# A change to a kernel

A Trainium2 kernel in Tile. Each change is traced through the code before it is run; then its result is given, and at the end why.

## The inputs

From the reference program:

~~~python
D_MODEL = 1024
BATCH = 1
SEQ = 512
DEPTH = 1
D_MIX = D_MODEL
N_MIXERS = 4
GROUP_W = D_MIX // N_MIXERS
HEAD_DIM = 64
N_HEADS_G = GROUP_W // HEAD_DIM
SSD_STATE = 128
SSD_CONV = 4
SSD_CHUNK = 128
RWKV_DECAY_LORA = 32
RWKV_A_LORA = 32
RWKV_GATE_LORA = 64
RWKV_GN_EPS = 64e-5
GLA_DK = GROUP_W // 2
GLA_HEAD_K = GLA_DK // N_HEADS_G
GLA_GATE_LORA = 16
GLA_GATE_TAU = 16.0
GLA_CHUNK = 64
MLSTM_CONV = 4
MLSTM_CHUNK = 64
N_EXPERTS = 32
TOP_K = 4
D_EXPERT = D_MODEL
SWIGLU_LIMIT = 7.0
SWIGLU_ALPHA = 1.702
EXPERT_BLOCK = 128
PLE_DIM = 256
DEEPNORM_ALPHA = (2 * DEPTH) ** 0.25
DEEPNORM_BETA = (8 * DEPTH) ** -0.25
LN_EPS = 1e-5
NORM_EPS = 1e-5
SSD_SPLITS = (GROUP_W, GROUP_W, SSD_STATE, SSD_STATE, N_HEADS_G)
RWKV_SPLITS = (GROUP_W, GROUP_W, GROUP_W, RWKV_DECAY_LORA, RWKV_A_LORA, RWKV_GATE_LORA)
GLA_SPLITS = (GLA_DK, GLA_DK, GROUP_W, GLA_GATE_LORA, GROUP_W)
MLSTM_SPLITS = (GROUP_W, GROUP_W, GROUP_W, N_HEADS_G, N_HEADS_G, GROUP_W)
~~~

The reference program's inputs, by name, type and shape:

~~~text
x: float32 [1, 512, 1024]
p: float32 [1, 1, 512, 256]
w_in: float32 [1, 1024, 3484]
w_out: float32 [1, 1024, 1024]
ln1_g: float32 [1, 1024]
ln1_b: float32 [1, 1024]
ssd_conv_w: float32 [1, 4, 512]
ssd_conv_b: float32 [1, 512]
ssd_a_log: float32 [1, 4]
ssd_dt_bias: float32 [1, 4]
ssd_d: float32 [1, 4]
ssd_norm_g: float32 [1, 256]
rwkv_mu: float32 [1, 896]
rwkv_w0: float32 [1, 256]
rwkv_w_up: float32 [1, 32, 256]
rwkv_a0: float32 [1, 256]
rwkv_a_up: float32 [1, 32, 256]
rwkv_g_up: float32 [1, 64, 256]
rwkv_k_k: float32 [1, 256]
rwkv_k_a: float32 [1, 256]
rwkv_r_k: float32 [1, 4, 64]
rwkv_ln_g: float32 [1, 256]
rwkv_ln_b: float32 [1, 256]
gla_gate_up: float32 [1, 16, 128]
gla_gate_b: float32 [1, 128]
gla_norm_g: float32 [1, 256]
mlstm_conv_w: float32 [1, 4, 512]
mlstm_conv_b: float32 [1, 512]
mlstm_i_b: float32 [1, 4]
mlstm_f_b: float32 [1, 4]
mlstm_norm_g: float32 [1, 256]
router_w: float32 [1, 1024, 32]
router_b: float32 [1, 32]
exp_w_gu: float32 [1, 32, 1024, 2048]
exp_b_gu: float32 [1, 32, 2048]
exp_w_down: float32 [1, 32, 1024, 1024]
exp_b_down: float32 [1, 32, 1024]
ple_gate_w: float32 [1, 1024, 1024]
ple_proj: float32 [1, 256, 1024]
ln2_g: float32 [1, 1024]
ln2_b: float32 [1, 1024]
~~~

## The kernel

This version passes the check below. Parts that the changes do not touch are left out, as marked.

~~~python
import math
from contextlib import ExitStack
import concourse.bass as bass
import concourse.tile as tile
from concourse import mybir
from concourse._compat import with_exitstack
F32 = mybir.dt.float32
F32R = mybir.dt.float32r
BF = mybir.dt.bfloat16
I32 = mybir.dt.int32
U32 = mybir.dt.uint32
AF = mybir.ActivationFunctionType
ALU = mybir.AluOpType
PSUM = bass.MemoryType.PSUM
DRAM = bass.MemoryType.DRAM
ALPHA = 2.0 ** 0.25
T = 512
D = 1024
E = 32
NT = 4
KT = 8
C0 = math.exp(-0.5)
SLOTS = {"rb": 14, "xh": 8, "wr": 2, "wh": 2, "wl": 2, "zb": 4, "zc": 7, "yy": 2, "rc": 4, "rd": 6, "mc": 5, "md": 4}
# ... lines 24 to 31 stand in the diff
          "mq0", "mq1", "mk0", "mk1", "gq", "gk"]
BI = {n: i for i, n in enumerate(BLOCKS)}
GROUPS = ["sz", "go", "mv", "gv", "mo"]
GI = {n: i for i, n in enumerate(GROUPS)}
PV = {}
def _pv(name, n):
    PV[name] = (sum(w for _, w in PV.values()), n)
for _n, _w in (("mu", 7), ("w0", 2), ("a0", 2), ("kk", 2), ("ka", 2), ("rk", 2), ("lng", 2), ("lnb", 2),
               ("scw", 16), ("scb", 4), ("ggb", 1), ("mcw", 16), ("mcb", 4)):
    _pv(_n, _w)
NPV = sum(w for _, w in PV.values())
@with_exitstack
def tile_hybrid_trunk(ctx: ExitStack, tc: tile.TileContext, A, out, dbg=None):
    nc = tc.nc
    v, s, g, pe, sy = nc.vector, nc.scalar, nc.gpsimd, nc.tensor, nc.sync
    const = ctx.enter_context(tc.tile_pool(name="const", bufs=1))
    dram = ctx.enter_context(tc.tile_pool(name="dram", bufs=1, space=DRAM))
    ident = const.tile([128, 128], F32, name="ident")
    g.memset(ident, 1.0)
    g.affine_select(out=ident, in_=ident, compare_op=ALU.is_equal, fill=0.0, base=0,
                    pattern=[[-1, 128]], channel_multiplier=1)
    ones = const.tile([128, 128], F32, name="ones")
    v.memset(ones, 1.0)
    tri = const.tile([128, 128], F32, name="tri")
    g.affine_select(out=tri, in_=ones, compare_op=ALU.is_ge, fill=0.0, base=0,
                    pattern=[[1, 128]], channel_multiplier=-1)
    x1d = dram.tile([T, D], F32, name="x1d")
    accd = dram.tile([T, D], F32, name="accd")
    ovt = dram.tile([128, E + 2], F32, name="ovt")
    ove = dram.tile([128, 1], I32, name="ove")
    R = {
        "rankm": const.tile([128, NT, E], F32, name="rankm"),
        "aux": const.tile([128, NT, E, 5], BF, name="aux"),
# ... lines 65 to 72 stand in the diff
        mixers(tc, nc, A, rbp, dram, mix, ctx, ident, ones, tri, x1d, accd, R, dbg)
    if dbg is not None and "acc" not in dbg:
        return
    moe(ctx, tc, nc, A, ident, rbp, R, x1d, accd, ovt, ove, out, dbg)
def _rsqrt(nc, pool, y, x, scale, eps, name):
    v = nc.vector
    z, a = pool.tile(y.shape, F32, name=name + "z"), pool.tile(y.shape, F32, name=name + "a")
    yi = y.bitcast(I32)
    if y.shape[-1] == 1:
        v.tensor_scalar(z, x, -0.5 * scale, -0.5 * eps, op0=ALU.mult, op1=ALU.add)
        v.tensor_scalar(yi, z.bitcast(I32), 1, None, op0=ALU.arith_shift_right)
        v.tensor_scalar(yi, yi, -1.0, 519526879.0, op0=ALU.mult, op1=ALU.add)
        for _ in range(3):
# ... lines 86 to 88 left out
    v.tensor_scalar(z, x, scale, eps, op0=ALU.mult, op1=ALU.add)
    v.tensor_scalar(yi, z.bitcast(I32), 1, None, op0=ALU.arith_shift_right)
    v.tensor_scalar(yi, yi, -1.0, 1597463007.0, op0=ALU.mult, op1=ALU.add)
    for _ in range(3):
# ... lines 93 to 95 left out
def mixers(tc, nc, A, rbp, dram, mix, ctx, ident, ones, tri, x1d, accd, R, dbg):
    v, s, g, pe, sy = nc.vector, nc.scalar, nc.gpsimd, nc.tensor, nc.sync
    mp = mix.enter_context(tc.tile_pool(name="mp", bufs=1))
    wk = mix.enter_context(tc.tile_pool(name="wk", bufs=1))
    wq = mix.enter_context(tc.tile_pool(name="wq", bufs=1))
    early = ExitStack()
    wrp = ctx.enter_context(tc.tile_pool(name="wrp", bufs=1, side="right"))
    wz = early.enter_context(tc.tile_pool(name="wz", bufs=1, side="right"))
    pg = mix.enter_context(tc.tile_pool(name="pg", bufs=1, space=PSUM))
    def tl(tag, shape, name, dtype=F32):
        return {"rb": rbp, "zb": wz, "zc": wz, "rd": wz, "wr": wrp, "yy": wq, "rc": wq, "mc": wq}.get(tag, wk).tile(shape, dtype, name=name, tag=tag, bufs=SLOTS[tag])
    def ps(tag, name):
        return pg.tile([128, 512], F32, name=name, tag=tag, bufs=BANKS[tag])
    def mm(o, l, r, start=True, stop=True, **kw):
# ... lines 110 to 113 left out
    def split(src, shape, name, hi="wh", lo="wl", raw="wr"):
# ... lines 115 to 124 left out
        for _ in range(n):
# ... lines 126 to 130 left out
    x2 = [split(A["xT"][:, 2 * h:2 * h + 2], W2, f"x{h}", "xh", "xh", "zb") for h in range(4)]
# ... lines 132 to 134 left out
    up = mp.tile([128, 256], F32, name="up")
# ... lines 136 to 195 left out
    def finish_tm(name, k, i, y, tag, pt="m"):
# ... lines 197 to 211 left out
        s.activation(dst, p, AF.Copy, scale=omu[:, i:i + 1])
        v.scalar_tensor_tensor(dst[:, 1:], p[:, :511], P("mu", i), dst[:, 1:], op0=ALU.mult, op1=ALU.add)
    HP = [(j, p, slice(64 * p, 64 * p + 64)) for j in range(2) for p in range(2)]
    def rwkv():
# ... lines 216 to 242 left out
        ep, em, eex = tl("rb", W2, "ep"), tl("rb", W2, "em"), sgw
        s.activation(ep, cs, AF.Exp, scale=-C0 / 2)
        s.activation(em, cs, AF.Exp, scale=C0 / 2)
        s.activation(eex, sgw, AF.Exp, scale=-C0 / 2)
# ... lines 247 to 252 left out
        s.activation(rn, rn, AF.Ln, scale=2.0 ** 20)
        s.activation(rn, rn, AF.Exp, scale=-0.5, bias=kb[:, 0:1])
# ... lines 255 to 305 left out
        g.iota(iu, pattern=[[-1, 16], [1, 32]], base=0, channel_multiplier=0)
# ... lines 307 to 315 left out
        for t_, src in zip(td, (Tx, Tn)):
# ... lines 317 to 340 left out
        SP = mp.tile([128, 2, 64], F32, name="SP")
        def turned(c):
            tk = slice(64 * c, 64 * c + 64)
            KT_, VU = tl("rd", [128, 256], "KT"), tl("rd", [128, 4, 64], "VU")
            p_ = ps("o", "kT")
            for j in range(2):
                pe.transpose(p_[:, 128 * j:128 * j + 128], KB[j][:, c].rearrange("p a b -> p (a b)"), ident)
                pe.transpose(p_[0:64, 256 + 128 * j:384 + 128 * j], rv_[:, j, tk], ident)
            s.activation(KT_, p_[:, 0:256], AF.Copy)
            s.activation(VU[0:64].rearrange("p a b -> p (a b)"), p_[0:64, 256:512], AF.Copy)
            return KT_, VU
        ahead = turned(0)
        for c in range(8):
# ... lines 354 to 370 left out
            pu = ps("r", "U")
# ... lines 372 to 384 left out
            for h in range(4):
                mm(pw[0:64, 64 * h:64 * h + 64], G[i][64:128, cc, h, 0], VU[64:128, h], start=False, stop=(h == 3),
                   skip_group_check=True, tile_position=(64, 0))
# ... lines 388 to 421 left out
        s.activation(t, p, AF.Identity, scale=H(w, 4 * i + 3), bias=H(b, i))
# ... lines 423 to 479 left out
        s.activation(ge, ge, AF.Exp, scale=-1.0)
# ... lines 481 to 484 left out
        s.activation(eq, ge, AF.Exp, scale=1.0 / 16)
        s.activation(ge, ge, AF.Exp, scale=-1.0 / 16)
        Z["la"], Z["ge"], Z["eq"] = la, ge, eq
    def wide(src, name, tag="mc"):
# ... lines 489 to 576 left out
    def mlstm():
        mq, mk, vm = Z["mq"], Z["mk"], Z["mv"]
        csp, Gr, one, nm = (tl("rc", [128, 512], n) for n in ("csp", "Gr", "one", "nm"))
# ... lines 580 to 582 left out
        v.tensor_tensor_scan(nm, one, Gr, 0.0, op0=ALU.mult, op1=ALU.max)
# ... lines 584 to 628 left out
    def gla():
# ... lines 630 to 642 left out
        g.tensor_tensor(c64(kd), c64(ki), elast.to_broadcast([128, 8, 64]), op=ALU.mult)
# ... lines 644 to 651 left out
        for c in range(7):
            i, cp = c // 2, c % 2
            r = slice(64 * cp, 64 * cp + 64)
            for h in range(4):
                mm(pc[cp][32 * h:32 * h + 32, 64 * i:64 * i + 64], kdt[r, i, 32 * h:32 * h + 32],
# ... lines 657 to 661 left out
        for c in range(NT):
            tk = slice(128 * c, 128 * c + 128)
            p = ps("m", "ga")
            for i in range(2):
                mm(p[:, 256 * i:256 * i + 256], ki[:, tk], qb[i][:, :, tk])
            at = tl("mc", [128, 4, 128], "at")
            v.tensor_tensor(at, p.rearrange("p (h t) -> p h t", h=4), mbd[:, None].to_broadcast([128, 4, 128]),
                            op=ALU.mult)
            po = ps("m", "go")
            for h in range(4):
                mm(po[:, 64 * h:64 * h + 64], at[:, h], vg[:, c, 64 * h:64 * h + 64], start=(h == 0), stop=(h == 3),
                   skip_group_check=True)
            for cp in range(2):
# ... lines 675 to 677 left out
                for h in range(4):
                    mm(po[64 * cp:64 * cp + 64, 64 * h:64 * h + 64], qb[h // 2][:, h % 2, t64], gs[:, 2 * c + cp],
                       start=False, skip_group_check=True)
# ... lines 681 to 683 left out
            gr = mp.tile([128, 2, 4], F32, name=f"grs{c}")
            s.activation(sq, po[:, 0:256], AF.Square)
            v.tensor_reduce(gr[:, 0], h64_(sq), axis=mybir.AxisListType.X, op=ALU.add)
            rsqrt(gr[:, 1], gr[:, 0], 1.0 / 64, 1e-5, f"gr{c}")
            v.tensor_tensor(h64_(y), h64_(po[:, 0:256]), gr[:, 1, :, None].to_broadcast([128, 4, 64]), op=ALU.mult)
            g.tensor_mul(y, y, Z["go"][:, c])
        finish_tm("y_gla", 4, NT - 1, y, "xh")
    def biases():
# ... lines 692 to 699 stand in the diff
        v.tensor_copy(trib, tri)
        v.tensor_copy(onb, ones)
        for i in range(NT):
            g.memset(R["auxi"][:, i, 0:1], 128.0 * i - EMPTY)
# ... lines 704 to 709 stand in the diff
            for q in range(3):
                sy.dma_start(b0[32 * q:32 * q + 32], A["bias"][:, cc])
            s.activation(bb, b0, AF.Copy)
            for n in (64, 32):
                g.tensor_sub(b0[0:n], b0[0:n], bb[0:n])
                s.activation(bb[0:n], b0[0:n], AF.Copy)
            sy.dma_start(R["biasd"][:, cc], bb)
    late = dbg is None or "x1" in dbg or "acc" in dbg
    xt, L = [], {}
    def residual():
        for n in ("ln1_g", "ln1_b"):
            L[n] = tl("xh", [128, D], n)
            sy.dma_start(L[n], A[n].to_broadcast([128, D]))
        L["rw"] = tl("mc", [128, KT, E], "rw")
        sy.dma_start(L["rw"], A["rw"])
        L["lgt"] = tl("md", [128, NT, E], "lgt")
        L["rb"] = mp.tile([128, E], F32, name="rb")
        sy.dma_start(L["rb"], A["rb"].to_broadcast([128, E]))
        lnT = mp.tile([128, 2, KT], F32, name="lnT")
        sy.dma_start(lnT, A["lnT"])
        L["rwg"] = tl("md", [128, KT, E], "rwg")
        g.tensor_tensor(L["rwg"], L["rw"], lnT[:, 0, :, None].to_broadcast([128, KT, E]), op=ALU.mult)
        p = ps("m", "fold")
        for k in range(KT):
            mm(p[:, 0:E], lnT[:, 1, k:k + 1].to_broadcast([128, 128]), L["rw"][:, k], start=(k == 0), stop=(k == KT - 1))
        for k in range(KT):
            mm(p[:, E:2 * E], ones, L["rwg"][:, k], start=(k == 0), stop=(k == KT - 1))
        L["rs"] = mp.tile([128, E], F32, name="rsum")
        v.tensor_add(L["rb"], L["rb"], p[:, 0:E])
        s.activation(L["rs"], p[:, E:2 * E], AF.Copy)
        for i in range(NT):
            xt.append(tl("xh", [128, D], f"xt{i}"))
            sy.dma_start(xt[i], A["xt"][:, i])
            s.activation(xt[i], xt[i], AF.Copy, scale=ALPHA)
    def mixed(p, i, kq, w, first, last):
# ... lines 745 to 758 left out
    def raw(look=False):
        n = R["n"]
        if n < len(seq) + OPT["ex"]:
            tag = (seq[:-2] + ["pp"] * OPT["ex"] + seq[-2:])[n]
        else:
            tag = seq[(n - OPT["ex"]) % len(seq)]
# ... lines 765 to 768 left out
        return R["pools"][tag].tile([128, D], F32, name="w", tag=tag, bufs=room[tag])
    def ahead(n):
        for _ in range(n):
            R["taken"].append(raw(look=True))
            w = raw()
            sy.dma_start(w, A["we"][0, len(R["pre"])])
            R["pre"].append(w)
    R["pre"], R["raw"], R["n"], R["at"], R["taken"] = [], raw, 0, {}, []
    R["peek"] = lambda: raw(look=True)
    def outproj():
        for h in range(2):
            banks = {}
            for n, kqs in enumerate(((2, 1), (0,))):
                w = [wout(h, kq) for kq in kqs]
                ahead(OPT["pf"].get((n, h), 0))
                for i in reversed(range(NT)):
                    if n == 0:
                        banks[i] = ps("pr"[i % 2], "mix")
                    for kq, u in zip(kqs, w):
                        mixed(banks[i], i, kq, u, kq == 2, kq == 0 and not (h == 1 and OPT["hold"]))
                    if n == 1 and not (h == 1 and OPT["hold"]):
                        added(banks[i], i, h)
        return banks
    mx = R["mx"]
    mi = mp.tile([128, NT, 8], U32, name="mi")
    st = mp.tile([128, NT, 2], F32, name="st")
    ag = mp.tile([128, NT, 2], F32, name="ag")
# ... lines 796 to 802 stand in the diff
                p = banks[i]
                mixed(p, i, 3, w3[h], False, True)
            else:
                p = ps("m" if OPT["hold"] else "pr"[(i + h) % 2], "mix")
                mixed(p, i, 3, w3[h], True, True)
            added(p, i, h, st[:, i, h:h + 1])
        v.tensor_scalar(ag[:, i, 0:1], st[:, i, 0:1], st[:, i, 1:2], -1.0 / D, op0=ALU.add, op1=ALU.mult)
        s.activation(mp.tile([128, D], BF, name="dev", tag="SS"), xt[i], AF.Square, bias=ag[:, i, 0:1], accum_out=ag[:, i, 1:2])
        rsqrt(rs[:, i, 0:1], ag[:, i, 1:2], 1.0 / D, 1e-5, f"ln{i}")
    def apply1(i):
        for h in range(2):
            y, hs = xt[i][:, 512 * h:512 * h + 512], slice(512 * h, 512 * h + 512)
            ln = OPT["lnt"][i][h]
# ... lines 816 to 818 left out
            else:
                if ln == "a":
                    v.tensor_mul(rs[:, i, 1:2], ag[:, i, 0:1], rs[:, i, 0:1])
                    s.activation(y, y, AF.Identity, scale=rs[:, i, 0:1], bias=rs[:, i, 1:2])
# ... lines 823 to 826 left out
        L["x", i] = (s if OPT["xq"] else sy).dma_start(x1d[128 * i:128 * i + 128], xt[i]).ins
        if i and OPT["aq"] == 0:
            (s if OPT["xq"] else sy).dma_start(accd[128 * i:128 * i + 128], xt[i])
        if dbg is not None and "acc" not in dbg:
            sy.dma_start(dbg["x1"][128 * i:128 * i + 128], xt[i])
    def router(i):
        lgt, oh = L["lgt"], R["oh"]
        xT = tl("xh", [128, KT, 128], "xT")
        for h in range(2):
            p = ps("m", "x1T")
            for k in range(4):
                pe.transpose(p[:, 128 * k:128 * k + 128], xt[i][:, 512 * h + 128 * k:512 * h + 128 * k + 128], ident)
            s.activation(flat(xT[:, 4 * h:4 * h + 4]), p, AF.Copy)
# ... lines 840 to 848 left out
        with nc.allow_low_precision(reason="sums of one 1 and three 0"):
# ... lines 850 to 861 left out
    def qk():
        for nm, i in (("mq", 0), ("mk", 2)):
            Z[nm] = tl("rb", W2, nm)
            for j in range(2):
                conv(f"{nm}{j}", "mcw", "mcb", i + j, Z[nm][:, j])
    def mvs():
        Z["mv"] = mp.tile([128, NT, 4, 65], F32, name="mv")
        g.memset(Z["mv"][:, :, :, 64:65], 1.0)
        for i, p in enumerate(projt("mv")):
            s.activation(Z["mv"][:, i, :, 0:64], h64_(p), AF.Copy)
    todo = {"S": small, "A": xs, "B": bc, "Z": lambda: group("sz", "silu"), "D": ssd, "I": biases, "g": go,
            "v": lambda: group("gv", "value"), "L": gla, "q": qk, "m": mvs, "o": lambda: group("mo", "tanh", "rb"),
            "M": mlstm}
    for c in OPT["order"]:
        todo[c]()
    early.close()
    R["bp"] = ctx.enter_context(tc.tile_pool(name="bp", bufs=1, side="right"))
    R["bias"] = R["bp"].tile([96, 3 * D], BF, name="bias")
    R["ring2"] = ctx.enter_context(tc.tile_pool(name="ring2", bufs=RING2, side="right"))
    R["pools"] = {"rb": rbp, "wr": wrp, "r2": R["ring2"]}
    if late:
# ... lines 883 to 885 left out
        ahead(OPT["pf"].get(3, 0))
        sy.dma_start(R["bias"], R["biasd"])
    if not late:
        return
    for i in reversed(range(NT)):
        norm1(i)
        if OPT["ap"] == 1 and i < NT - 1:
            apply1(i + 1)
        router(i)
        if OPT["ap"] == 0:
            apply1(i)
    for i in {0: (), 1: (0,), 2: (3, 2, 1, 0), 3: (0, 3, 2, 1)}[OPT["ap"]]:
        apply1(i)
    if OPT["aq"] >= 2:
# ... lines 900 to 919 stand in the diff
    dp = ctx.enter_context(tc.tile_pool(name="dp", bufs=2))
    R["pools"]["r3"] = ctx.enter_context(tc.tile_pool(name="ring3", bufs=RING3))
    tp = ctx.enter_context(tc.tile_pool(name="tp", bufs=1))
    R["pools"]["pp"] = tp
    ppt = []
# ... lines 925 to 974 stand in the diff
        for q in range(2):
            g.tensor_copy(R["aux"][:, :, :, q], R["auxi"][:, :, q:q + 1].to_broadcast([128, NT, E]))
        for q in range(2, 5):
            v.tensor_copy(R["aux"][:, :, :, q], gw)
# ... lines 979 to 997 stand in the diff
            return True
        tag, n = R["peek"]()
        old = waits.get((tag, n))
# ... lines 1001 to 1007 stand in the diff
    srcs = []
# ... lines 1009 to 1015 stand in the diff
        waits[tag, n] = i
    def pump():
        while len(ring) < len(srcs) and unit(None, srcs[len(ring)]):
            pass
    for i in range(len(srcs)):
        kept[i] = False
    def used(i):
        kept[i] = True
        pump()
    def turned(sources, name):
        p = bank("tr", "tr")
        out = []
        for n, src in enumerate(sources):
# ... lines 1029 to 1053 stand in the diff
                used(base(e) + 2 * k + 1)
    def down(p, e, hT, ks, last):
        m = None
        for k in ks:
            for c in range(4):
                w = ring[base(e) + 16 + k][:, 256 * c:256 * c + 256]
                m = ordered(pe.matmul(p[32 * c:32 * c + 32, 0:256], hT[:, k % 2, 32 * (k // 2):32 * (k // 2) + 32], w,
                                      start=False, stop=(k == KT - 1), tile_position=(0, 32 * c)))
            if last:
                used(base(e) + 16 + k)
        return m
    def swiglu(p):
        a, b, c = (dp.tile([128, 256], F32, name=n, tag=n, bufs=AB) for n in "abc")
        v.tensor_scalar(a, p[:, 0:256], 7.0, None, op0=ALU.min)
        s.activation(c, a, AF.Sigmoid, scale=1.702)
        v.tensor_scalar(b, p[:, 256:512], 7.0, -7.0, op0=ALU.min, op1=ALU.max)
        v.scalar_tensor_tensor(b, b, 1.0, a, op0=ALU.add, op1=ALU.mult)
        v.tensor_mul(b, b, c)
# ... lines 1072 to 1079 stand in the diff
        at = base(OPT["em"]) - 3
        pT, *pw = ring[at:at + 3]
        for i in range(NT):
            ppt.append(tp.tile([128, D], F32, name=f"pp{i}", tag="pp", bufs=NT))
            tk = slice(128 * i, 128 * i + 128)
            for h in range(2):
                p = bank("gu", "emb")
                n = slice(512 * h, 512 * h + 512)
                for k in range(2):
                    ordered(pe.matmul(p, pT[:, 512 * k:512 * k + 512][:, tk], pw[k][:, n], start=(k == 0), stop=(k == 1)))
                s.activation(ppt[i][:, n], p, AF.Copy)
        for i in range(3):
# ... lines 1092 to 1099 stand in the diff
        v.tensor_tensor_scan(f2(pos), on, f2(fl), 0.0, op0=ALU.mult, op1=ALU.add)
        tot = ep.tile([128, 1], I32, name="otot")
        v.tensor_copy(tot, pos[:, 3, E - 1:E])
        v.tensor_scalar(pos, pos, R["row"], -1.0, op0=ALU.subtract, op1=ALU.add)
        v.scalar_tensor_tensor(M, pos, 0.0, fl, op0=ALU.is_equal, op1=ALU.mult)
        tab = ep.tile([128, E + 2], F32, name="otab")
        v.tensor_add(tab[:, 0:E], M[:, 0], M[:, 1])
# ... lines 1107 to 1116 stand in the diff
        sy.dma_start(ovt, tab)
        sy.dma_start(ove, ei)
        row = ep.tile([1, 128], I32, name="orow")
        sy.dma_start(row, ove.rearrange("p o -> o p"))
        return tot, row
    def overflow(then):
        with tc.tile_pool(name="ov", bufs=1) as ov:
            n = nc.values_load(tot[0:1, 0:1], min_val=0, max_val=24)
            with tc.For_i(0, n, 1) as j:
                e = nc.values_load(row[0:1, bass.ds(j, 1)], engines=[mybir.EngineType.SP], min_val=0, max_val=E - 1)
                tab = ov.tile([128, E + 2], F32, name="tab")
                sy.dma_start(tab, ovt[bass.ds(j, 1)].to_broadcast([128, E + 2]))
                w32 = ov.tile([128, NT, E], F32, name="w32")
                rk = ov.tile([128, NT, 4], F32, name="rk")
                oneh = tab[:, None, 0:E].to_broadcast([128, NT, E])
                v.tensor_tensor(w32, R["rankm"], oneh, op=ALU.mult)
                v.tensor_reduce(rk[:, :, 0], w32, axis=mybir.AxisListType.X, op=ALU.add)
                v.tensor_scalar(rk[:, :, 0], rk[:, :, 0], tab[:, E:E + 1], None, op0=ALU.subtract)
                for q in range(3):
                    v.tensor_tensor(w32, R["aux"][:, :, :, 2 + q], oneh, op=ALU.mult)
                    v.tensor_reduce(rk[:, :, 1 + q], w32, axis=mybir.AxisListType.X, op=ALU.add)
                ax = ov.tile([128, NT, 5], BF, name="ax")
                v.tensor_copy(ax[:, :, 0:2], R["auxi"])
                v.tensor_copy(ax[:, :, 2:5], rk[:, :, 1:4])
                pt = ov.tile([128, NT, 128], BF, name="pt")
                p = bank("tr", "tr")
                for i in range(NT):
                    v.tensor_scalar(pt[:, i], R["iota"], rk[:, i, 0:1], None, op0=ALU.is_equal)
                    pe.matmul(p[:, 0:5], pt[:, i], ax[:, i], start=(i == 0), stop=(i == NT - 1))
                d = ov.tile([128, 8], F32, name="d")
                gi_ = ov.tile([128, 1], I32, name="gi")
                v.tensor_copy(d[:, 0:5], p[:, 0:5])
                v.scalar_tensor_tensor(gi_, d[:, 0:1], EMPTY, d[:, 1:2], op0=ALU.add, op1=ALU.add)
                v.tensor_add(d[:, 3:4], d[:, 2:3], d[:, 3:4])
                v.tensor_add(d[:, 3:4], d[:, 3:4], d[:, 4:5])
                def big(name):
                    return ring2.tile([128, D], F32, name=name, tag="r2", bufs=RING2)
                x = big("x")
                g.memset(x, 0.0)
                g.indirect_dma_start(out=x, out_offset=None, in_=x1d,
                                     in_offset=bass.IndirectOffsetOnAxis(ap=gi_, axis=0),
                                     bounds_check=T - 1, oob_is_err=False)
                def turn_(src, n, name):
                    t = big(name).rearrange("p (k t) -> p k t", t=128)
                    for h in range(n // 4):
                        p = bank("tr", "tr")
                        for k in range(4):
                            pe.transpose(p[:, 128 * k:128 * k + 128], src[:, 512 * h + 128 * k:512 * h + 128 * k + 128],
                                         ident)
                        v.tensor_copy(t[:, 4 * h:4 * h + 4].rearrange("p a b -> p (a b)"), p)
                    return t
                def product(ps, xT, units, view, o):
                    for k in range(KT):
                        wt = big("wt")
                        sy.dma_start(wt[:, None], A["we"][bass.ds(e, 1), units[k]].rearrange("o p n -> p o n"))
                        for i in range(2):
                            pe.matmul(ps[i], xT[:, k], view(wt, i), start=(k == 0), stop=(k == KT - 1))
                    bb = big("bb")
                    sy.dma_start(bb, A["bias"][bass.ds(e, 1), o:o + D].to_broadcast([128, D]))
# ... lines 1176 to 1181 left out
                xT = turn_(x, KT, "xT")
                act = big("act")
                for h in range(2):
                    ps = [bank("gu", f"gu{i}") for i in range(2)]
                    gl = product(ps, xT, range(h, 16, 2), gl_, D * h)
# ... lines 1187 to 1189 left out
                    s.activation(hs_, a, AF.Sigmoid, scale=1.702)
                    v.tensor_scalar(b, b, 7.0, -7.0, op0=ALU.min, op1=ALU.max)
                    v.scalar_tensor_tensor(b, b, 1.0, a, op0=ALU.add, op1=ALU.mult)
                    v.tensor_mul(hs_, hs_, b)
                hT = turn_(act, KT, "hT")
                ps = [bank("dn", f"dn{i}") for i in range(2)]
                y = product(ps, hT, range(16, 24), dn_, 2 * D)
                v.tensor_scalar(y, y, d[:, 3:4], None, op0=ALU.mult)
                g.indirect_dma_start(out=accd, out_offset=bass.IndirectOffsetOnAxis(ap=gi_, axis=0),
                                     in_=y, in_offset=None, compute_op=ALU.add, bounds_check=T - 1, oob_is_err=False)
                then()
# ... lines 1201 to 1251 stand in the diff
        turn[0] += 1
        w = ring2.tile([128, D], F32, name="w", tag="r2", bufs=RING2)
        q.dma_start(w, src)
        hi, lo = (pools[i][0].tile([128, D], F32R, name=x, tag=pools[i][1], bufs=pools[i][2]) for i, x in enumerate(("wh", "wl")))
        s.activation(hi, w, AF.Copy)
        (g if turn[0] % 8 in OPT['pt'] else v).tensor_sub(lo, w, hi.bitcast(F32))
        return hi, lo
    r3 = R["pools"]["r3"]
    def transposed(src):
        hi, lo = (r3.tile([128, KT, 128], F32R, name="h" + x, tag="r3", bufs=RING3) for x in "hl")
        for h in range(2):
            p = bank("tr", "tr")
            for k in range(4):
                pe.transpose(p[:, 128 * k:128 * k + 128], src[:, 512 * h + 128 * k:512 * h + 128 * k + 128], ident)
            p = p.rearrange("p (k t) -> p k t", t=128)
            s.activation(hi[:, 4 * h:4 * h + 4], p, AF.Copy, scale=ALPHA)
            v.scalar_tensor_tensor(lo[:, 4 * h:4 * h + 4], p, ALPHA, hi[:, 4 * h:4 * h + 4].bitcast(F32), op0=ALU.mult,
                                   op1=ALU.subtract)
        return hi, lo
    with tc.issue_after(last), tc.issue_after(put_):
        wg = [weights(A["pgw"][k], ((rbp, "rb", SLOTS["rb"]),) * 2 if k < SLOTS["rb"] // 2 else ((r3, "r3", RING3),) * 2,
                      q=sy if k < OPT["wk"] else g) for k in range(KT)]
    tl = ctx.enter_context(tc.tile_pool(name="tl", bufs=1))
    l2 = []
    def finish():
        hs = []
        for i in range(NT):
            hs.append(ring2.tile([128, D], F32, name=f"h{i}", tag="r2", bufs=RING2))
            for n in (slice(0, 512), slice(512, D)):
                hl = sy.dma_start(hs[i][:, n], accd[128 * i:128 * i + 128, n]).ins
            if dbg is not None and "acc" in dbg:
                sy.dma_start(dbg["acc"][128 * i:128 * i + 128], hs[i])
        if not l2:
            l2.extend(xp.tile([128, D], F32, name=n, tag=f"xg{i}") for i, n in enumerate(("l2g", "l2b")))
            for t_, n in zip(l2, ("ln2_g", "ln2_b")):
                with tc.issue_after(hl):
                    sy.dma_start(t_, A[n].to_broadcast([128, D]))
        for i in range(NT):
            hT = transposed(hs[i])
# ... lines 1291 to 1323 left out
def _lay_out(inp, experts=True):
# ... lines 1325 to 1369 left out
    if experts:
        gu = a["exp_w_gu"][0].reshape(E, KT, 128, 2, 2, 2, 256).transpose(0, 1, 4, 2, 5, 3, 6).reshape(E, 16, 128, D)
# ... lines 1372 to 1376 left out
def kernel(**inputs):
# ... lines 1378 to 1383 left out
    arrays, A = {}, {}
    for name, a in _lay_out({n: inputs[n] for n in _INS}).items():
        arrays[f"in_{name}_dram"] = a
        A[name] = nc.dram_tensor(f"in_{name}_dram", a.shape, _mybir.dt.from_np(a.dtype), kind="ExternalInput").ap()
    outs = []
    for i, (shape, dtype) in enumerate(_OUTS):
        dt = _mybir.dt.from_np(_np.dtype(dtype))
        outs.append(nc.dram_tensor(f"out_{i}_dram", shape, dt, kind="ExternalOutput").ap())
# ... lines 1392 to 1395 left out
~~~

## The check

Each version is built for the chip and then run in the instruction-level simulator with its race detector on. The run must end, and the outputs must be finite and agree with the reference within bounds. A version can fail by a data race, a semaphore race, a deadlock, NaN or inf, wrong values, a read of memory that it has not written, or a refusal by the build. The simulator fills memory that was never written with NaN and refuses most reads of bytes that still belong to an earlier tile. Tile gives a tile its slot at its first write; tiles of one tag take their slots in the order in which the code first writes them, while other ready work may be reordered; a deadlock over slots is found when the kernel is built.

## Change 1, to the kernel above

~~~diff
--- before.py
+++ after.py
@@ -24,8 +24,10 @@
 BANKS = {"r": 2, "o": 1, "p": 2, "m": 3}
 RING2 = 8
 RING3, XG, AB = 8, 2, 2
-CAP = 96
-NS = CAP // 32
+NS = 3
+BIG = 18
+TURN = [0, 1] + sorted(range(2, 32), key=lambda r: (r - 1.5) / (BIG - 2) if r < BIG else (r - BIG + 0.7) / (32 - BIG))
+GROUPS_OF = [NS if r < BIG else NS - 1 for r in range(32)]
 OPT = {"conv": ("sx0",), "lnt": ("vv","va","aa","va"), "lov": ("zb",), "pl": (0,5,8,13,16,21), "pt": (), "em": 20, "wk": 6, "ml": 0, "hold": 0, "gm": (0,), "pe": 0, "order": "SABZDIgvLqmoM", "wm": (10,8,0), "bn": (), "ad": (), "rb": (2,0,3), "pf": {(0,1):15}, "ex": 4, "xq": 1, "aq": 1,  "ap": 2, "t1": (8,8), "pa": 1,  "op": ((2,1),(0,))}
 EMPTY = 4096.0
 BLOCKS = ["lora", "rk0", "rk1", "rr0", "rr1", "rv0", "rv1", "small", "sx0", "sx1", "sB", "sC",
@@ -65,8 +67,9 @@
         "cnt": const.tile([128, E], F32, name="cnt"),
         "biasd": dram.tile([96, 3 * D], BF, name="biasd"),
         "sel": const.tile([96, E], BF, name="sel"),
-        "iota": const.tile([128, 128], BF, name="iota"), "iota3": const.tile([128, NS, 4, 32], BF, name="iota3"),
-        "row": const.tile([128, 1], F32, name="row"), "auxi": const.tile([128, NT, 2], BF, name="auxi"), "mx": const.tile([128, NT, 8], F32, name="mx"), "oh": const.tile([128, NT, 4, E], BF, name="oh"),
+        "iota": const.tile([128, 128], BF, name="iota"), "iotas": {NS: const.tile([128, 4, 32 * NS], BF, name="iotas")},
+        "row": const.tile([128, 1], F32, name="row"), "own": const.tile([96, 1], F32, name="own"),
+        "e32": const.tile([128, E], F32, name="e32"), "onb": const.tile([128, 128], BF, name="onb"), "trib": const.tile([128, 128], BF, name="trib"), "auxi": const.tile([128, NT, 2], BF, name="auxi"), "mx": const.tile([128, NT, 8], F32, name="mx"), "oh": const.tile([128, NT, 4, E], BF, name="oh"),
     }
     rbp = ctx.enter_context(tc.tile_pool(name="rbp", bufs=1, side="right"))
     with ExitStack() as mix:
@@ -692,8 +695,7 @@
         it = tl("md", [128, 128], "it", I32)
         g.iota(it, pattern=[[1, 128]], base=1, channel_multiplier=0)
         v.tensor_copy(R["iota"], it)
-        for c in range(4):
-            v.tensor_copy(R["iota3"][:, :, c], R["iota"][:, 0:CAP].rearrange("p (s t) -> p s t", t=32))
+        v.tensor_copy(R["iotas"][NS], R["iota"][:, None, 0:32 * NS].to_broadcast([128, 4, 32 * NS]))
         v.tensor_scalar(i32f, it[:, 0:E], -1.0, None, op0=ALU.add)
         g.iota(it[:, 0:1], pattern=[[1, 1]], base=0, channel_multiplier=1)
         v.tensor_copy(R["row"], it[:, 0:1])
@@ -704,6 +706,8 @@
         g.tensor_copy(R["auxi"][:, :, 1:2], R["row"][:, :, None].to_broadcast([128, NT, 1]))
         for q in range(3):
             v.tensor_copy(R["sel"][32 * q:32 * q + 32], ident[32 * q:32 * q + 32, 32 * q:32 * q + 32])
+            v.tensor_scalar(R["own"][32 * q:32 * q + 32], R["row"][32 * q:32 * q + 32], 32.0 * q, None, op0=ALU.subtract)
+        v.tensor_copy(R["e32"], i32f)
         for c in range(6):
             cc = slice(512 * c, 512 * c + 512)
             b0, bb = tl("mc", [96, 512], "b0"), tl("md", [96, 512], "bb", BF)
@@ -796,7 +800,7 @@
     rs = mp.tile([128, NT, 2], F32, name="rs")
     mskb = mp.tile([128, NT, E], BF, name="mskb")
     i32f = mp.tile([128, E], F32, name="i32f")
-    trib, onb = mp.tile([128, 128], BF, name="trib"), mp.tile([128, 128], BF, name="onb")
+    trib, onb = R["trib"], R["onb"]
     def norm1(i):
         for h in range(2):
             if h == 1 and OPT["hold"]:
@@ -900,20 +904,23 @@
         with tc.issue_after(L["x", 0]):
             for i in reversed(range(OPT["aq"] - 2, NT)):
                 s.dma_start(accd[128 * i:128 * i + 128], xt[i])
-    p = ps("r", "rank")
+    ranked(nc, R, ps("r", "rank"), mskb)
+def ranked(nc, R, p, mskb, order=lambda m: m):
+    mm = lambda o, l, r, start, stop: order(nc.tensor.matmul(o, l, r, start=start, stop=stop))
+    onb, trib = R["onb"], R["trib"]
     for i in range(NT):
         for k in range(i):
             mm(p[:, E * i:E * i + E], onb, mskb[:, k], start=(k == 0), stop=False)
         mm(p[:, E * i:E * i + E], trib, mskb[:, i], start=(i == 0), stop=True)
     for k in range(NT):
         mm(p[:, 128:128 + E], onb, mskb[:, k], start=(k == 0), stop=(k == NT - 1))
-    v.tensor_tensor(R["rankm"].rearrange("p a b -> p (a b)"), p[:, 0:NT * E], mskb.rearrange("p a b -> p (a b)"), op=ALU.mult)
-    v.tensor_copy(R["cnt"], p[:, 128:128 + E])
+    nc.vector.tensor_tensor(R["rankm"].rearrange("p a b -> p (a b)"), p[:, 0:NT * E], mskb.rearrange("p a b -> p (a b)"), op=ALU.mult)
+    nc.vector.tensor_copy(R["cnt"], p[:, 128:128 + E])
 def moe(ctx, tc, nc, A, ident, rbp, R, x1d, accd, ovt, ove, out, dbg):
     v, s, g, pe, sy = nc.vector, nc.scalar, nc.gpsimd, nc.tensor, nc.sync
     ring2, bias = R["ring2"], R["bias"]
     xp = ctx.enter_context(tc.tile_pool(name="xp", bufs=1))
-    xg = [xp.tile([128, NS, 256], F32, name=f"xg{i}", tag=f"xg{i}") for i in range(XG)]
+    xg = [xp.tile([128, D], F32, name=f"xg{i}", tag=f"xg{i}") for i in range(XG)]
     g.memset(xg[0], 0.0)
     ep = ctx.enter_context(tc.tile_pool(name="ep", bufs=1))
     hp = ctx.enter_context(tc.tile_pool(name="hp", bufs=1))
@@ -925,50 +932,95 @@
     pp = ctx.enter_context(tc.tile_pool(name="pp", bufs=1, space=PSUM))
     def bank(tag, name):
         return pp.tile([128, 512], F32, name=name, tag=tag, bufs={"tr": 2, "gu": 3, "dn": 3}[tag])
-    x1q, accq = (t.rearrange("t (c n) -> (t c) n", c=4) for t in (x1d, accd))
+    accq = accd.rearrange("t (c n) -> (t c) n", c=4)
+    ixt = ep.tile([96, E], I32, name="ixt")
     ixs = ep.tile([128, E, NS], I32, name="ixs")
     gate = ep.tile([128, E, NS], F32, name="gate")
     off = ep.tile([128, 1], F32, name="off")
     for c in range(4):
         g.memset(off[32 * c:32 * c + 32], 4 * EMPTY + c)
     def onehots(e, pool):
-        pt = pool.tile([128, NT, NS, 128], BF, name="pt")
+        n = GROUPS_OF[e]
+        pt = pool.tile([128, NT, 128 * NS], BF, name="pt")
         for i in range(NT):
-            v.tensor_scalar(pt[:, i].rearrange("p s c -> p (s c)"), R["iota3"].rearrange("p s c t -> p (s c t)"),
+            v.tensor_scalar(pt[:, i, 0:128 * n], R["iotas"][n].rearrange("p c t -> p (c t)"),
                             R["rankm"][:, i, e:e + 1], None, op0=ALU.is_equal)
         return pt
-    def place(e, src):
-        t = dp.tile([128, NS], F32, name="tok")
-        v.tensor_add(t, src[:, :, 0], src[:, :, 1])
-        return v.tensor_scalar(ixs[:, e], t, 4.0, off, op0=ALU.mult, op1=ALU.add)
-    def picked(pt, rhs, n):
+    def picked(e, pt, rhs, n, tokens, quarters):
         p = bank("tr", "tr")
-        m = None
-        for s_ in range(NS):
+        ns, m = GROUPS_OF[e], None
+        if quarters:
+            for s_ in range(ns):
+                for i in range(NT):
+                    m = ordered(pe.matmul(p[:, 8 * s_:8 * s_ + n], pt[:, i, s_:128 * ns:ns], rhs(i), start=(s_ == 0 and i == 0),
+                                          stop=(s_ == ns - 1 and i == NT - 1), skip_group_check=True))
+        x = None
+        if tokens:
             for i in range(NT):
-                m = ordered(pe.matmul(p[:, 8 * s_:8 * s_ + n], pt[:, i, s_], rhs(i), start=(s_ == 0 and i == 0),
-                                      stop=(s_ == NS - 1 and i == NT - 1), skip_group_check=True))
-        d = dp.tile([128, NS, 5], F32, name="d")
-        v.tensor_copy(d[:, :, 0:n], p[:, 0:8 * NS].rearrange("p (a b) -> p a b", b=8)[:, :, 0:n])
-        return m, d
+                m = ordered(pe.matmul(p[0:32 * ns, 32:34], pt[:, i, 0:32 * ns], rhs(i)[:, 0:2], start=(not quarters and i == 0),
+                                      stop=(i == NT - 1), skip_group_check=True))
+            t = dp.tile([96, 1], F32, name="tokn")
+            v.tensor_scalar(t[0:32 * ns], p[0:32 * ns, 33:34], EMPTY, None, op0=ALU.add)
+            x = v.tensor_tensor(ixt[0:32 * ns, e:e + 1], p[0:32 * ns, 32:33], t[0:32 * ns], op=ALU.add)
+        if quarters:
+            d = dp.tile([128, NS, 5], F32, name="d")
+            v.tensor_copy(d[:, 0:ns, 0:n], p[:, 0:8 * ns].rearrange("p (a b) -> p a b", b=8)[:, :, 0:n])
+            t = dp.tile([128, NS], F32, name="tok")
+            v.tensor_add(t[:, 0:ns], d[:, 0:ns, 0], d[:, 0:ns, 1])
+            v.tensor_scalar(ixs[:, e, 0:ns], t[:, 0:ns], 4.0, off, op0=ALU.mult, op1=ALU.add)
+            t = dp.tile([128, NS], F32, name="gsum")
+            v.tensor_add(t[:, 0:ns], d[:, 0:ns, 2], d[:, 0:ns, 3])
+            v.tensor_add(gate[:, e, 0:ns], t[:, 0:ns], d[:, 0:ns, 4])
+        return m, x
     state = {"pin": False}
     def ordered(m):
         if state["pin"]:
             tc.keep_in_program_order(m)
         return m
     def first():
-        m, d = picked(onehots(0, ep), lambda i: R["auxi"][:, i], 2)
-        x = place(0, d)
+        m, x = picked(0, onehots(0, dp), lambda i: R["auxi"][:, i], 2, True, False)
         return m.ins, x.ins, load(0)
+    eid, eii = ep.tile([128, E], F32, name="eid"), ep.tile([128, E], I32, name="eii")
+    sel2, marks = ep.tile([96, E], BF, name="sel2"), ep.tile([128, NT, E], BF, name="marks")
+    def listed():
+        n = 32 * (NS - 1)
+        R["iotas"][NS - 1] = ep.tile([128, 4, n], BF, name="iotas2")
+        g.tensor_copy(R["iotas"][NS - 1], R["iota"][:, None, 0:n].to_broadcast([128, 4, n]))
+        e32, add = R["e32"], dict(axis=mybir.AxisListType.X, op=ALU.add)
+        row = lambda t: t[:, None].to_broadcast([128, E, E])
+        col = lambda t: t[:, :, None].to_broadcast([128, E, E])
+        R["oh2"] = ep.tile([128, NT, 4, E], BF, name="oh2")
+        key, pos, pk = (ep.tile([128, n], F32, name=x) for n, x in ((E, "key"), (E, "pos"), (4 * NT, "pk")))
+        v.scalar_tensor_tensor(key, R["cnt"], 32.0, e32, op0=ALU.mult, op1=ALU.subtract)
+        for e in range(2):
+            v.memset(key[:, e:e + 1], 1e6 - 1e5 * e)
+        big = lambda: dp.tile([128, E, E], BF, name="big", bufs=1)
+        t = big()
+        v.tensor_tensor(t, row(key), col(key), op=ALU.is_gt)
+        v.tensor_reduce(pos, t, **add)
+        oh = R["oh"].rearrange("p i a e -> p (i a) e")
+        t = big()[:, 0:4 * NT]
+        v.tensor_tensor(t, oh, pos[:, None].to_broadcast([128, 4 * NT, E]), op=ALU.mult)
+        v.tensor_reduce(pk, t, **add)
+        v.tensor_tensor(R["oh2"].rearrange("p i a e -> p (i a) e"), e32[:, None].to_broadcast([128, 4 * NT, E]),
+                        pk[:, :, None].to_broadcast([128, 4 * NT, E]), op=ALU.is_equal)
+        with nc.allow_low_precision(reason="sums of one 1 and three 0"):
+            v.tensor_reduce(marks, R["oh2"].rearrange("p i a e -> p i e a"), **add)
+        t = big()
+        v.tensor_tensor(t, row(pos), col(e32), op=ALU.is_equal)
+        v.tensor_tensor(t, t, row(e32), op=ALU.mult)
+        v.tensor_reduce(eid, t, **add)
+        v.tensor_copy(eii, eid)
+        return v.tensor_scalar(sel2, eid[0:96], R["own"], None, op0=ALU.is_equal)
     def gates():
-        mx, oh = R["mx"], R["oh"]
+        mx, oh = R["mx"], R["oh2"]
         gt, gs = ep.tile([128, NT, 4], F32, name="gt"), ep.tile([128, NT], F32, name="gs")
         v.tensor_tensor(gt, mx[:, :, 0:4], mx[:, :, 0:1].to_broadcast([128, NT, 4]), op=ALU.subtract)
         s.activation(gt, gt, AF.Exp)
         v.tensor_reduce(gs, gt, axis=mybir.AxisListType.X, op=ALU.add)
         v.reciprocal(gs, gs)
         v.scalar_tensor_tensor(gt, gt, 1.0 / ALPHA, gs[:, :, None].to_broadcast([128, NT, 4]), op0=ALU.mult, op1=ALU.mult)
-        og = dp.tile([128, NT, 4, E], F32, name="og", bufs=1)
+        og = dp.tile([128, NT, 4, E], F32, name="big", bufs=1)
         v.tensor_tensor(og, oh, gt[:, :, :, None].to_broadcast([128, NT, 4, E]), op=ALU.mult)
         gw = ep.tile([128, NT, E], F32, name="gw")
         v.tensor_reduce(gw, og.rearrange("p t a e -> p t e a"), axis=mybir.AxisListType.X, op=ALU.add)
@@ -979,19 +1031,13 @@
             if q < 4:
                 v.tensor_sub(gw, gw, R["aux"][:, :, :, q])
     def dispatch(e):
-        _, d = picked(onehots(e, dp), lambda i: R["aux"][:, i, e], 5)
-        if e:
-            place(e, d)
-        t = dp.tile([128, NS], F32, name="gsum")
-        v.tensor_add(t, d[:, :, 2], d[:, :, 3])
-        v.tensor_add(gate[:, e], t, d[:, :, 4])
+        picked(e, onehots(e, dp), lambda i: R["aux"][:, i, e], 5, e > 0, True)
     def load(e):
-        for s_ in range(NS):
-            last = g.indirect_dma_start(out=xg[e % XG][:, s_], out_offset=None, in_=x1q,
-                                        in_offset=bass.IndirectOffsetOnAxis(ap=ixs[:, e, s_:s_ + 1], axis=0),
-                                        bounds_check=4 * T - 1, oob_is_err=False).ins
-        return last
-    ring, kept, waits = [], {}, {}
+        n = 32 * GROUPS_OF[e]
+        return g.indirect_dma_start(out=xg[TURN.index(e) % XG][0:n], out_offset=None, in_=x1d,
+                                    in_offset=bass.IndirectOffsetOnAxis(ap=ixt[0:n, e:e + 1], axis=0),
+                                    bounds_check=T - 1, oob_is_err=False).ins
+    ring, kept, waits, place = [], {}, {}, {}
     def unit(tag_of, src):
         if R["pre"]:
             ring.append(R["pre"].pop(0))
@@ -1001,7 +1047,13 @@
         if old is not None and not kept[old]:
             return False
         w = R["raw"]()
-        sy.dma_start(w, src)
+        if isinstance(src, tuple):
+            j, u = src
+            if j not in place:
+                place[j] = nc.values_load(eii[0:1, TURN[j]:TURN[j] + 1], engines=[mybir.EngineType.SP], min_val=0, max_val=E - 1)
+            sy.dma_start(w[:, None], A["we"][bass.ds(place[j], 1), u].rearrange("o p n -> p o n"))
+        else:
+            sy.dma_start(w, src)
         waits[tag, n] = len(ring)
         ring.append(w)
         return True
@@ -1009,7 +1061,7 @@
     for e in range(E):
         if e == OPT["em"]:
             srcs += [A["pT"], A["pproj"][0], A["pproj"][1]]
-        srcs += [A["we"][e, u] for u in range(24)]
+        srcs += [A["we"][e, u] if e < 2 else (e, u) for u in range(24)]
     base = lambda e: 24 * e + (3 if e >= OPT["em"] else 0)
     npre = len(R["pre"])
     for i, (tag, n) in enumerate(R["taken"]):
@@ -1029,25 +1081,33 @@
             for j in range(2):
                 ordered(pe.transpose(p[:, 256 * n + 128 * j:256 * n + 128 * j + 128], src[:, 128 * j:128 * j + 128], ident))
         for n, nm in enumerate(name):
-            t = hp.tile([128, 2, 128], F32, name=nm, tag=nm[0], bufs=2 * NS)
+            t = hp.tile([128, 2, 128], F32, name=nm, tag="h", bufs=2 * NS)
             s.activation(t.rearrange("p a b -> p (a b)"), p[:, 256 * n:256 * n + 256], AF.Copy)
             out.append(t)
         return out
-    def xq(e, s_):
-        return xg[e % XG][:, s_]
+    def tokens(j):
+        n = 32 * GROUPS_OF[TURN[j]]
+        t = hp.tile([128, KT, 96], F32, name="x", tag="x", bufs=2)
+        for h in range(2):
+            p = bank("tr", "tr")
+            for k in range(4):
+                c = 512 * h + 128 * k
+                ordered(pe.transpose(p[:, n * k:n * k + n], xg[j % XG][0:n, c:c + 128], ident[0:n, 0:n]))
+            s.activation(t[:, 4 * h:4 * h + 4, 0:n], p[:, 0:4 * n].rearrange("p (k n) -> p k n", k=4), AF.Copy)
+        return t
     def opened(e, tag, o, w):
         p = bank(tag, tag)
-        sel = R["sel"][:, e:e + 1].to_broadcast([96, 32])
+        sel = (R["sel"] if e < 2 else sel2)[:, TURN[e]:TURN[e] + 1].to_broadcast([96, 32])
         for c in range(4):
             with tc.issue_after(mm0) if e == 0 else ExitStack():
                 ordered(pe.matmul(p[32 * c:32 * c + 32, 0:w], sel, bias[:, o + w * c:o + w * c + w], start=True, stop=False,
                                   tile_position=(0, 32 * c)))
         return p
-    def up(p, e, xT, ks, last):
+    def up(p, e, xT, g_, ks, last):
         for k in ks:
             for c in range(4):
                 w = ring[base(e) + 2 * k + c // 2][:, 512 * (c % 2):512 * (c % 2) + 512]
-                ordered(pe.matmul(p[32 * c:32 * c + 32], xT[:, k % 2, 32 * (k // 2):32 * (k // 2) + 32], w,
+                ordered(pe.matmul(p[32 * c:32 * c + 32], xT[:, k, g_:32 * GROUPS_OF[TURN[e]]:GROUPS_OF[TURN[e]]], w,
                                   start=False, stop=(k == KT - 1), tile_position=(0, 32 * c)))
             if last:
                 used(base(e) + 2 * k)
@@ -1072,8 +1132,9 @@
         return b
     def put(e, s_, p):
         y = dp.tile([128, 256], F32, name="y", bufs=4)
-        last = s.activation(y, p[:, 0:256], AF.Copy, scale=gate[:, e, s_:s_ + 1]).ins
-        return last, g.indirect_dma_start(out=accq, out_offset=bass.IndirectOffsetOnAxis(ap=ixs[:, e, s_:s_ + 1], axis=0),
+        r = TURN[e]
+        last = s.activation(y, p[:, 0:256], AF.Copy, scale=gate[:, r, s_:s_ + 1]).ins
+        return last, g.indirect_dma_start(out=accq, out_offset=bass.IndirectOffsetOnAxis(ap=ixs[:, r, s_:s_ + 1], axis=0),
                                           in_=y, in_offset=None, compute_op=ALU.add, bounds_check=4 * T - 1,
                                           oob_is_err=False).ins
     def embed():
@@ -1092,8 +1153,12 @@
             used(at + i)
     def blocks():
         fl, pos, M = (ep.tile([128, 4, E], F32, name=n) for n in ("ofl", "opos", "oM"))
+        cap, over = (ep.tile([128, E], F32, name=n) for n in ("ocap", "over"))
+        v.memset(cap[:, 0:BIG], 32.0 * NS)
+        v.memset(cap[:, BIG:E], 32.0 * NS - 32)
+        v.tensor_sub(over, R["cnt"], cap)
         for b in range(4):
-            v.tensor_scalar(fl[:, b], R["cnt"], 128.0 * b + CAP, None, op0=ALU.is_gt)
+            v.tensor_scalar(fl[:, b], over, 128.0 * b, None, op0=ALU.is_gt)
         f2 = lambda t: t.rearrange("p a b -> p (a b)")
         on = ep.tile([128, 4 * E], F32, name="oon")
         v.memset(on, 1.0)
@@ -1107,10 +1172,10 @@
         for b in range(2, 4):
             v.tensor_add(tab[:, 0:E], tab[:, 0:E], M[:, b])
         for b in range(4):
-            v.tensor_scalar(M[:, b], M[:, b], 128.0 * b + CAP, None, op0=ALU.mult)
+            v.scalar_tensor_tensor(M[:, b], cap, 128.0 * b, M[:, b], op0=ALU.add, op1=ALU.mult)
         v.tensor_reduce(tab[:, E:E + 1], f2(M), axis=mybir.AxisListType.X, op=ALU.add)
-        idx = ep.tile([128, E], F32, name="oidx")
-        v.scalar_tensor_tensor(idx, R["iota"][:, 0:E], -1.0, tab[:, 0:E], op0=ALU.add, op1=ALU.mult)
+        idx = M[:, 0]
+        v.tensor_mul(idx, eid, tab[:, 0:E])
         v.tensor_reduce(tab[:, E + 1:E + 2], idx, axis=mybir.AxisListType.X, op=ALU.add)
         ei = ep.tile([128, 1], I32, name="oei")
         v.tensor_copy(ei, tab[:, E + 1:E + 2])
@@ -1201,51 +1266,56 @@
     mm0, ix0, ld0 = first()
     pump()
     state["pin"] = True
-    xT = turned([xq(0, 0), xq(0, 1)], ["x0", "x1"]) + turned([xq(0, 2)], ["x2"])
+    xT = tokens(0)
     with tc.issue_after(ix0), tc.issue_after(ld0):
-        n = T if OPT["aq"] == 1 else 128 if OPT["aq"] == 0 else 128 * (OPT["aq"] - 2)
-        if n:
-            g.dma_start(accd[0:n], x1d[0:n])
+        g.dma_start(accd, x1d)
         for t in xg[1:]:
             g.memset(t, 0.0)
-        gates()
-    for e in range(E):
-        more = e + 1 < E
-        pu = opened(e, "gu", 0, 512)
-        up(pu, e, xT[0], range(KT), False)
-        h0 = swiglu(pu)
-        pu = opened(e, "gu", 0, 512)
-        up(pu, e, xT[1], range(KT), False)
-        h1 = swiglu(pu)
-        if e == 0:
-            dispatch(0)
-            dispatch(1)
-            load(1)
+        listed()
+    for j in range(E):
+        r, more = TURN[j], j + 1 < E
+        ns = GROUPS_OF[r]
+        act, hT, nxt = [], [], None
+        def upper(g_):
+            pu = opened(j, "gu", 0, 512)
+            last = g_ == ns - 1
+            if last:
+                up(pu, j, xT, g_, range(4), True)
+                hT.extend(turned(act, ["h"] * len(act)))
+                up(pu, j, xT, g_, range(4, KT), True)
+            else:
+                up(pu, j, xT, g_, range(KT), False)
+            act.append(swiglu(pu))
+        upper(0)
+        if j == 0:
+            ranked(nc, R, bank("tr", "tr"), marks, ordered)
+            gates()
+        if ns > 2:
+            upper(1)
+        if j == 0:
+            dispatch(TURN[0])
+            dispatch(TURN[1])
+            load(TURN[1])
             tot, row = blocks()
-        if e + 2 < E:
-            dispatch(e + 2)
-        if e and e + 1 < E:
-            load(e + 1)
-        pu = opened(e, "gu", 0, 512)
-        up(pu, e, xT[2], range(4), True)
-        hT = turned([h0, h1], ["h0", "h1"])
-        up(pu, e, xT[2], range(4, KT), True)
-        h2 = swiglu(pu)
-        if e == OPT["em"]:
+        if j + 2 < E:
+            dispatch(TURN[j + 2])
+        if j and more:
+            load(TURN[j + 1])
+        upper(ns - 1)
+        if j == OPT["em"]:
             embed()
-        pd = [opened(e, "dn", 2048, 256) for _ in range(2)]
-        down(pd[0], e, hT[0], range(KT), False)
-        put(e, 0, pd[0])
-        down(pd[1], e, hT[1], range(4), False)
-        nxt = turned([xq(e + 1, 0), xq(e + 1, 1)], ["x0", "x1"]) if more else []
-        t = turned([h2] + [xq(e + 1, 2)] * more, ["h2", "x2"][:1 + more])
-        hT += t[:1]
-        xT = nxt + t[1:]
-        down(pd[1], e, hT[1], range(4, KT), False)
-        put(e, 1, pd[1])
-        pd.append(opened(e, "dn", 2048, 256))
-        down(pd[2], e, hT[2], range(KT), True)
-        last, put_ = put(e, 2, pd[2])
+        for g_ in range(ns):
+            pd = opened(j, "dn", 2048, 256)
+            if g_ == ns - 2:
+                down(pd, j, hT[g_], range(5), False)
+                hT += turned(act[-1:], ["h"])
+                if more:
+                    nxt = tokens(j + 1)
+                down(pd, j, hT[g_], range(5, KT), False)
+            else:
+                down(pd, j, hT[g_], range(KT), g_ == ns - 1)
+            last, put_ = put(j, g_, pd)
+        xT = nxt
     state["pin"] = False
     turn = [0]
     def weights(src, pools, q=sy):
~~~

### Trace

1. The hunks, in order.
 - Constants: `NS = 3`, `BIG = 18`, the permutation `TURN`, `GROUPS_OF` (3 groups for ranks 0-17, else 2).
 - R: `iotas`, `own`, `e32`, `onb`, `trib` in const; `iota3` goes.
 - `biases`: writes `iotas[3]`, `own`, `e32`.
 - `ranked` becomes a function; `xg` becomes `[128, D]`.
 - `picked`: slot order changes and token indices `ixt` are added. `first` uses dp.
 - `listed`: sorts experts by count into `eid`, `eii`, `sel2`, `marks`, `oh2`. `gates` reads `oh2`.
 - `load`: one gather of rows. `unit`: register-indexed weight DMA from j = 2.
 - `tokens`, `opened`, `up`, `put`, `blocks` and the expert loop change to rank order.

2. Constants. TURN starts 0, 1; then r=2 has key 0.031, r=18 0.05, r=3 0.094. The last is r=31 (0.979) after r=17 (0.969). It is a permutation of 0..31, so `TURN.index(e)` is always found.

3. Do the new const tiles have writers before their reads? `trib` and `onb` are written by the two `tensor_copy` lines in `biases`, `e32` after `i32f` is written, and `own[32q+i] = row - 32q = i` after `row`. `own` covers 96 partitions in three 32-row writes. Const grows by about 900 B less the 768 B of `iota3` and plus the `iotas` tile of 768 B, while mp loses 512 B. Net growth is about 160 B; the total cannot be formed from the printed lines.

4. `ranked` in the mixers. The operands are bf16, and the direct matmul has explicit start/stop. Groups run one after another in one bank; a later start clears bits, not finished data, as the Trainium skill's PSUM page says. The helper `mm` body is left out, but the new lambda does not need it.

5. `picked`, bits. With quarters, the first matmul (s_=0, i=0) has start and clears the bank on all four quadrants. Columns 8..12 and 16..20 then find clear bits and overwrite, then add. The token columns 32:34 start with `start=False` when quarters is true: the bits there are clear, so i=0 overwrites. In `first`, quarters is false and `start=(not quarters and i == 0)` gives the clear. Written widths are 5 per group, and the copy reads `[:, :, 0:n]` only.

6. Slot mapping. `pt` columns are c*32ns + t with value t+1. The slice `s_:128*ns:ns` gives 128 columns (ns=3, s_=2: ceil(382/3)=128), so partition 32c+k is slot s_+ns*k of quarter c. `up` reads `xT[:, k, g_:32*ns:ns]`, 32 columns, column k being slot g_+ns*k. These agree with `gate` and `ixs` of the same group.
 Token index: (128i-4096) + (row+4096) is the row; an empty slot is 4096, above T-1, and is skipped. The multiples of 128 are exact in bf16.

7. Features. `tokens` transposes `xg[..][0:n, 128*(4h+k)..]` with `ident[0:n, 0:n]`, output 128 by n, 4n ≤ 384 columns, one bank. It lands in `t[:, 4h+k, 0:n]`. Before, chunk k came from quarter k//2, half k%2, that is column 128k: the same. Only `0:n` of `t` is read later, so the unwritten columns 64..95 of a two-group tile stay unread.

8. Unwritten rows of `xg`? `g.memset(xg[0], 0.0)` and the memset of `xg[1:]` precede the gathers. A skipped row keeps zero or an older token, both finite, with gate 0 and an out-of-range `ixs`. `load(TURN[j+1])` fills xg[(j+1)%2], whose last reader was `tokens(j-1)`, and Tile orders the tracked access.

9. `listed`. `t[a,b] = key[b] > key[a]`, so pos[a] counts larger keys. Keys 32*cnt-e are distinct; experts 0 and 1 have 1e6 and 9e5 against at most 16384, so they keep ranks 0 and 1. This makes `first` before the sort right, and the static `A["we"][e, u]` for e<2. `eid[r]` sums e where pos[e]==r, exact in bf16 up to 31. The bf16 reduction `marks` sits under `allow_low_precision`; the others write F32. `big` has one slot of 2048 B: each tile's last reader precedes the next first write, and `og` is also 2048 B.

10. Does `sel2` pick the right bias? `sel2[p, r] = (eid[r] == p%32)` sums the three bf16 parts of row eid[r]. `sel` serves turns 0 and 1, where both agree.

11. Rewritten `rankm` and `cnt`. `first` reads the old `rankm`, `listed` the old `cnt`; both precede the second `ranked` in program order. `gates` fills `aux` from `oh2`, and `dispatch` follows. Everything after is in rank order: `blocks` compares `cnt` to `cap`, the overflow one-hot selects rank, and `eid*tab` gives the real expert. The base `cap + 128b` suits `R["iota"]` counting from 1. `idx = M[:, 0]` overwrites after the reduction that reads M.

12. Could `values_load` read `eii` before it is written? Slots are rb 14, wr 2, r2 8, r3 8, pp 4: 36. Unit 48 (j=2) needs slots freed by `used`, first called in `upper(2)` of j=0, after `listed()`. So the write comes first in program order. The address form matches the overflow loop's `bass.ds(e, 1)`. Thirty SP values are loaded, but only neighbouring ones are live together; the register allocator is not printed.

13. Slots and PE order at j=0. `tokens(0)` takes two tr banks, each freed by a ScalarE copy. The pinned `ranked` needs `marks`, which depends only on earlier work. `swiglu` has two `b` slots: act0 and act1 are transposed inside the last `upper`, before the third `swiglu`. With ns=2, act0 is transposed in `upper(1)`. In `down` with ns=2, g_=0 runs k 0..4, turns act[-1], fetches tokens, then k 5..7; g_=1 has `last` true. With ns=3 the split is at g_=1. Every unit is marked once per expert: 16 in `up`, 8 in `down`. The h tag has 6 slots against 3 per expert.

14. Space. hp: x 2×3072 B plus h 6×1024 B, the same 12288 B as two tags of 6×1024. ep gains roughly 2.8 KB and loses the 3072 B `pt` and 128 B `oidx`. xg shares its tag with the 4096 B `l2g`/`l2b`, so its slot was already that size.

15. Races on DRAM: `accd` is copied whole before any `put`, and accumulates stay on one tensor that Tile orders. In one scatter, each partition that holds a token names a different quarter-row, so no in-range index repeats.

16. Weighing. No fault was met. The riskiest new access is the SP read of `eii` feeding the weight address; `listed()` ahead of the loop and the 36-slot ring close it. What remains is the register allocation and the small const growth. The forecast is that the version passes.

Verdict before the run: it passes the check (chance of passing: 77 in 100).

### Result

The version passed the check. It also gave the right result on a Trainium2 chip.

## Why change 1 passed

A near version read memory that it had not written, or went out of bounds:

~~~text
RuntimeError: Attempt to read data for psum tensor tr_4186 (id: 200) accessed memory that's potentially conflicting with
  - tr_4088 (line 934, id: 198)
~~~

From that version to this one:

~~~diff
--- before.py
+++ after.py
@@ -950,15 +950,14 @@
         p = bank("tr", "tr")
         ns, m = GROUPS_OF[e], None
-        if tokens:
-            for i in range(NT):
-                m = ordered(pe.matmul(p[0:32 * ns, 32:34], pt[:, i, 0:32 * ns], rhs(i)[:, 0:2], start=(i == 0), stop=(i == NT - 1),
-                                      skip_group_check=True))
         if quarters:
             for s_ in range(ns):
                 for i in range(NT):
-                    m = ordered(pe.matmul(p[:, 8 * s_:8 * s_ + n], pt[:, i, s_:128 * ns:ns], rhs(i), start=(not tokens and s_ == 0 and i == 0),
+                    m = ordered(pe.matmul(p[:, 8 * s_:8 * s_ + n], pt[:, i, s_:128 * ns:ns], rhs(i), start=(s_ == 0 and i == 0),
                                           stop=(s_ == ns - 1 and i == NT - 1), skip_group_check=True))
         x = None
         if tokens:
+            for i in range(NT):
+                m = ordered(pe.matmul(p[0:32 * ns, 32:34], pt[:, i, 0:32 * ns], rhs(i)[:, 0:2], start=(not quarters and i == 0),
+                                      stop=(i == NT - 1), skip_group_check=True))
             t = dp.tile([96, 1], F32, name="tokn")
             v.tensor_scalar(t[0:32 * ns], p[0:32 * ns, 33:34], EMPTY, None, op0=ALU.add)
~~~

The riskiest place is the shared PSUM bank in `picked`. By the Trainium skill's PSUM page, a start clears has-written bits only in the bank on the quadrants that its matmul writes, and a matmul without it adds where a bit is set.

The passing order issues the quarter product first, `p[:, 8 * s_:8 * s_ + n]` over 128 partitions with `start=(s_ == 0 and i == 0)`. All four quadrants are cleared, so the later columns `32:34` may use `start=False`. In `first()` the quarters are off; the token matmul then carries the start, and only its `0:32 * ns` partitions are read.

The near version put the token matmuls first: their start covered `p[0:32 * ns]`, 96 partitions for three groups and 64 for two. The quarter matmuls had `not tokens and ...`, hence no start on partitions 96-127 (64-127 for two groups). There such a matmul adds to what the bank holds wherever an earlier tile left the bit set, so the simulator found a read of bytes still owned by an earlier `tr` tile, `tr_4088`. The refused read is that add; the message names no instruction. On a chip those quadrants would likely add onto stale sums (not run).

The trace in hindsight. The forecast was right. Step 5 decided it: the first quarter matmul "clears the bank on all four quadrants", and `first` gets its own start.
Step 3 is false at "grows by about 900 B less the 768 B of `iota3` and plus the `iotas` tile of 768 B": `own`, `e32`, `onb` and `trib` add 4 + 128 + 256 + 256 = 644 B, or 672 B if `own` is padded to 32 B. Less mp's 512 B that gives 132 or 160 B, so its stated net of about 160 B fits only the padded sum.
Steps 12 and 16 left register allocation open, and steps 3 and 16 the const growth; the pass settles both for this build. Step 12's ring count rests partly on the left-out slot sequence.

To carry over. When matmul groups of different partition heights share a PSUM bank under one start flag, check that the first matmul issued covers every 32-partition quadrant that later groups write, in each combination of the optional groups.
